# A change to a kernel

A Trainium2 kernel in raw Bass. Each change is traced through the code before it is run; then its result is given, and at the end why.

## The inputs

From the reference program:

~~~python
D_MODEL = 2048
BATCH = 1
SEQ = 256
DEPTH = 1
CHUNK = 64
LEFT_CHUNKS = 8
BAND = LEFT_CHUNKS + 1
MIX_WIDTH = D_MODEL
ATTN_WIDTH = MIX_WIDTH // 2
POOL_WIDTH = MIX_WIDTH - ATTN_WIDTH
HEAD_DIM = 128
N_HEADS = ATTN_WIDTH // HEAD_DIM
REL_CLIP = 128
POOL_WINDOWS = (2, 4, 8, 16)
N_POOL_GROUPS = len(POOL_WINDOWS)
POOL_GROUP = POOL_WIDTH // N_POOL_GROUPS
IN_WIDTH = 3 * ATTN_WIDTH + POOL_WIDTH
D_FF = 5632
CONV_WIDTH = 3
NORM_EPS = 1e-6
DEPTH_2 = 2
Q_BLOCK = 128
N_A = DEPTH_2 // 2
N_B = DEPTH_2 - N_A
RWKV_HEAD = 64
RWKV_HEADS = D_MODEL // RWKV_HEAD
DECAY_LORA = max(32, int(round(1.8 * D_MODEL ** 0.5 / 32)) * 32)
AAA_LORA = max(32, int(round(1.8 * D_MODEL ** 0.5 / 32)) * 32)
GN_EPS = 64e-5
DIFF_HEADS = D_MODEL // 256
DIFF_HEAD_DIM = D_MODEL // DIFF_HEADS // 2
SUBLN_EPS = 1e-5
DEEPNORM_ALPHA = (2.0 * DEPTH_2) ** 0.25
DEEPNORM_BETA = (8.0 * DEPTH_2) ** -0.25
LN_EPS = 1e-5
_drawn_inputs = setup_inputs
def setup_inputs(seed=0):
    out = dict(first_inputs(seed))
    for name, value in second_inputs(seed + 1).items():
        if name != "x":
            out[name + "_2"] = value
    return out
def setup_inputs(seed=0):
    import zlib
    import numpy as np
    out = dict(_drawn_inputs(seed))
    spreads = {}
    factors = {'pre_mix_g': 2.82,
     'rel_bias': 3.571,
     'pool_scale': 2.963,
     'post_mix_g': 2.988,
     'pre_ffn_g': 3.003,
     'conv_b': 5.853,
     'post_ffn_g': 4.209,
     'a_w1_2': 60.31,
     'a_w2_2': 58.872,
     'a_k_k_2': 200.0,
     'a_k_a_2': 4.022,
     'a_gn_g_2': 50.032,
     'a_gn_b_2': 200.0,
     'b_subln_g_2': 8.0,
     'ln_b_2': 3.824}
    for name, (base, spread) in spreads.items():
        noise = np.random.default_rng([zlib.crc32(name.encode()), seed]).standard_normal(out[name].shape)
        drawn = base * np.exp(spread * noise) if base else spread * noise
        out[name] = __import__('jax').numpy.asarray(drawn.astype(out[name].dtype))
    for name, factor in factors.items():
        out[name] = (out[name] * factor).astype(out[name].dtype)
    return out
~~~

## The kernel

This version passes the check below. Parts that the changes do not touch are left out, as marked.

~~~python
import math
from contextlib import ExitStack
import numpy as np
import concourse.bass as bass
from concourse import mybir
F32 = mybir.dt.float32
F32R = mybir.dt.float32r
ALU = mybir.AluOpType
ACT = mybir.ActivationFunctionType
AX = mybir.AxisListType
ds = bass.ds
P = 128
T = 256
D = 2048
KD = D // P
# ... lines 16 to 19 left out
CHUNK = 64
NCH = T // CHUNK
# ... lines 22 to 25 left out
GN_EPS = 64e-5
# ... lines 27 to 32 left out
PARAMS = [("pre_mix_g", KD), ("post_mix_g", KD), ("pre_ffn_g", KD), ("post_ffn_g", KD),
          ("pool_scale", HT), ("conv_w", 3 * 2 * KF), ("conv_b", 2 * KF),
          ("a_mu_proj_2", 4 * KD), ("a_mu_lora_2", 2 * KD), ("a_w0_2", KD), ("a_a0_2", KD),
          ("a_k_k_2", KD), ("a_k_a_2", KD), ("a_r_k_2", KD), ("a_gn_g_2", KD), ("a_gn_b_2", KD),
          ("ln_g_2", 2 * KD), ("ln_b_2", 2 * KD), ("b_subln_g_2", 2), ("b_lambda_2", 4)]
COL = {}
_n = 0
for _name, _cols in PARAMS:
# ... lines 41 to 47 stand in the diff
for _name, _cols in CONSTS:
    CCOL[_name] = _n
    _n += _cols
N_CONST = _n
def constants():
    c = np.zeros((P, N_CONST), np.float32)
    def put(name, a):
        c[:, CCOL[name]:CCOL[name] + a.shape[1]] = a
    p = np.arange(P)[:, None]
# ... lines 57 to 63 stand in the diff
    put("pairsel", np.repeat(np.arange(64)[None] // 2 == 15, P, 0))
    put("expand", (np.arange(D)[None] // 64 == p))
    q = [p, p + P]
    seen = [(t // CHUNK) <= (x // CHUNK) for x in q]
    put("band", np.concatenate([np.where(s, 0.0, NEG) for s in seen], 1))
# ... lines 69 to 73 left out
    same = (col // 64) == h
# ... lines 75 to 77 left out
KU = 4
UNIT_COLS = 256
RAW = 8
# ... lines 81 to 84 left out
    def __call__(self, sem, k=1, what=""):
# ... lines 86 to 91 left out
    def total(self, sem, what=""):
# ... lines 93 to 97 left out
        self.c, self.iters, self.per = counts, iters, per
# ... lines 99 to 101 left out
        self.c.reg, self.c.per, self.c.used = i, self.per, set()
# ... lines 103 to 114 left out
def program(nc, h):
    root = ExitStack()
    sems = {}
    def sem(name):
        sems[name] = root.enter_context(nc.semaphore(name))
        return sems[name]
    def sb(scope, name, shape, dt=F32):
        return scope.enter_context(nc.sbuf_tensor(name, shape, dt))
    def dram(name, shape):
        return nc.dram_tensor(name, shape, F32, kind="Internal").ap()
    with root:
# ... lines 126 to 132 stand in the diff
        QUARTER = CF[:, CCOL["quarter"]:CCOL["quarter"] + CHUNK]
        HEADSEL = CF[:, CCOL["headsel"]:CCOL["headsel"] + CHUNK]
        PAIRSEL = CF[:, CCOL["pairsel"]:CCOL["pairsel"] + CHUNK]
        STACK = CF[:, CCOL["stack"]:CCOL["stack"] + CHUNK]
# ... lines 137 to 141 left out
        RAWW = sb(root, "raw_w", [P, RAW, KU, UNIT_COLS])
        WHI = sb(root, "w_hi", [P, SPL, KU, UNIT_COLS], F32R)
        X = sb(root, "x", [P, KD, T])
# ... lines 145 to 151 left out
        with ExitStack() as s1:
# ... lines 153 to 156 left out
            ZQ, ZK, U = (Z[:, n * HT:(n + 1) * HT, :] for n in range(3))
# ... lines 158 to 162 left out
            PA = sb(s1, "pool_a", [P, HT, T])
            PB = sb(s1, "pool_b", [P, HT, T])
# ... lines 165 to 176 left out
        with ExitStack() as s1:
            B2, B2H, B2L = operand_buffer(s1, "ff")
            Y = sb(s1, "y", [P, KD, T])
# ... lines 180 to 185 left out
        V = X
        with ExitStack() as s1:
            K = sb(s1, "k", [P, KD, T])
            RK = sb(s1, "r_kappa", [P, 2, KD, T])
            R, KAP = RK[:, 0, :, :], RK[:, 1, :, :]
            BET = sb(s1, "beta", [P, KD, T])
# ... lines 192 to 214 left out
            with ExitStack() as s2:
                G4 = sb(s2, "silu_g", [P, KD, T])
                with ExitStack() as s3:
                    LT, TT = (sb(s3, n, [P, 2, CHUNK // 2, CHUNK // 2]) for n in ("lt_blocks", "inverse"))
                BON = sb(s2, "bonus", [P, KD, T])
# ... lines 220 to 227 stand in the diff
            FOUR_PAIRS = [b[:, 2 * n:2 * n + 2, :] for b in (HT3, HT3B) for n in range(2)]
        with ExitStack() as s1:
            C4, C4H, C4L = operand_buffer(s1, "wkv_out")
# ... lines 231 to 250 left out
        BANKS = root.enter_context(nc.psum_tensor("acc", [P, 4, 2 * T], F32))
        ACC = [BANKS[:, i, :] for i in range(4)]
        AUX = [root.enter_context(nc.psum_tensor(f"aux{i}", [P, 512], F32)) for i in range(4)]
        loaded, const_in = sem("params_loaded"), sem("consts_loaded")
        x_in = [sem(f"x_loaded{q}") for q in range(4)]
        side = sem("side_loaded")
        pool_w_in, pool_mix_ready = sem("pool_w_loaded"), sem("pool_mix_ready")
        landed = [sem(f"raw_landed{i}") for i in range(RAW)]
        hi_made = sem("hi_made")
        lo_made = sem("lo_made")
        unit_done = sem("unit_done")
# ... lines 262 to 289 left out
        rows_out, bon_wide, bon_done = sem("bonus_rows_out"), sem("bonus_wide"), sem("bonus_done")
# ... lines 291 to 304 left out
        t_zero, cross_zero, s_read = sem("t_zeroed"), sem("cross_zeroed"), sem("wkv_s_read")
        v_done, vc_ready, w_done, ws_ready = sem("v_tok_turned"), sem("v_tok_ready"), sem("wkv_w_done"), sem("wkv_xw_ready")
# ... lines 307 to 315 stand in the diff
        dist_in, lam_prod, lam_sum, lam_exp = sem("dist_loaded"), sem("lam_products"), sem("lam_sum"), sem("lam_exp")
        d_scored, d_read, d_max, d_exp, d_probs = sem("diff_scored"), sem("diff_scores_read"), sem("diff_maxed"), sem("diff_exp"), sem("diff_probs")
        d_turned, d_pt, d_pv, o_out = sem("diff_turned"), sem("diff_probs_t"), sem("diff_pv"), sem("diff_o")
        o_sum, o_var, o_rstd, o_wide = sem("o_sum"), sem("o_var"), sem("o_rstd"), sem("o_rstd_wide")
# ... lines 320 to 327 stand in the diff
        GROUPS = [(0, 16), (16, 16), (32, 12)]
        W1S = RAWW[:, 0:3, :, :].rearrange("p a b c -> p (a b c)").rearrange("p (w k n) -> p w k n", w=2, k=KD)
        W2S = RAWW[0:LORA + 1, 4:8, :, :].rearrange("p a b c -> p (a b c)").rearrange("p (w n) -> p w n", w=2)
        H = CHUNK // 2
        UNITS = 8 * (8 + 4 + 4)
        for _, tiles in GROUPS:
            UNITS += 8 * (tiles // 2 + 4)
        OPERANDS = 4 + 8 + 8 + 4
        WOVEN = [(0, B3, R), (2, A3, V), (3, B3, G4)]
# ... lines 337 to 353 left out
        DEPTH_W_O = (2, 3, 0, 1)
        def heads_at(n, table, later=0):
            return [h_ for h_, at_ in enumerate(table) if at_ + later == n]
        def diff_steps(n, first, per=4, over=8):
            return [h_ for h_ in range(over) if first + per * h_ == n]
        WIDE_AT = [38, 41, 44, 47, 55, 57, 59, 61]
        GATE_AT = [42, 46, 50, 54, 59, 61, 65, 68]
        BEFORE_Q = ALL_TILES + 2 * KD + 8
# ... lines 362 to 367 stand in the diff
        STEPS = [(g, c) for g in range(4) for c in range(NCH)]
        def part(x, h, f, c):
            return x[64 * h:64 * h + 64, f, c * CHUNK:(c + 1) * CHUNK]
        @block.sync
        def _(sp):
            seen = Counts(sp)
            def weights(iters, at, ku=KU, kt0=0, by_depth=0):
                if by_depth:
                    for n in range(8):
                        w, col = at(0, n % 2)
                        sp.wait_ge(unit_done, seen(unit_done))
                        sp.dma_start(RAWW[:, n, :, :], w.rearrange("(k p) n -> p k n", p=P)[:, n // 2 * ku:(n // 2 + 1) * ku, ds(col, UNIT_COLS)])\
                          .then_inc(landed[n], 16)
                    iters -= 1
                if not iters:
                    return
                with seen.loop(iters, {unit_done: RAW}) as i:
                    for b in range(2):
                        w, col = at(i, b)
                        col = col + by_depth
                        wk = w.rearrange("(k p) n -> p k n", p=P)
                        for q in range(4):
                            u = 4 * b + q
                            sp.wait_ge(unit_done, seen(unit_done))
                            sp.dma_start(RAWW[:, u, 0:ku, :],
                                         wk[:, kt0 + q * ku:kt0 + (q + 1) * ku, ds(col, UNIT_COLS)])\
                              .then_inc(landed[u], 16)
            sp.dma_start(PV[:, :], h["params"]).then_inc(loaded, 16)
# ... lines 396 to 426 left out
            def load_t(n):
# ... lines 428 to 430 left out
                for hh in range(2):
                    for b in range(2):
                        at = 64 * hh + H * b
                        sp.dma_start(TB[at:at + H, m, :, H * b:H * b + H], src[c, hh, b, :, 4 * g:4 * g + 4, :])\
                          .then_inc(t_loaded[m], 16)
            def store_lt(f):
                sp.wait_ge(lt_ready, f + 1)
                dst = lt_dram[8 * f:8 * f + 8].rearrange("(c h) b s t -> h b s c t", h=2)
                for hh in range(2):
                    for b in range(2):
                        at = 64 * hh + H * b
                        sp.dma_start(dst[hh, b], (XS, US)[f % 2][at:at + H, :, H * b:H * b + H]).then_inc(lt_stored[f % 2], 16)
            def woven_weights(n):
                s_, i, b, q = WOVEN[n // 32][0], n % 32 // 8, n // 4 % 2, n % 4
# ... lines 445 to 448 left out
                else:
                    sp.wait_ge(unit_done, RAW + UNITS + (n - 4 if 8 <= n < 24 else n - 8) + 1)
                wk = h["a_w_in_2"][0, s_].rearrange("(k p) n -> p k n", p=P)
                sp.dma_start(RAWW[:, slot_of(n), :, :], wk[:, q * KU:(q + 1) * KU, i * 512 + b * 256:i * 512 + b * 256 + UNIT_COLS])\
                  .then_inc(landed[slot_of(n)], 16)
            def lora_weights_1():
                sp.wait_ge(unit_done, RAW + UNITS + 4)
                for w, n in enumerate(("a_w1_2", "a_a1_2")):
                    sp.dma_start(W1S[:, w, :, :], h[n][0].rearrange("(k p) n -> p k n", p=P)).then_inc(lora_in, 16)
            def lora_weights_2():
                sp.wait_ge(unit_done, RAW + UNITS + 12)
# ... lines 460 to 474 left out
            seen(unit_done, NW)
            sp.wait_ge(inverted, 1)
            sp.dma_start(t_dram, TT[:, :, :, :]).then_inc(t_stored, 16)
            sp.wait_ge(t_zero, 1)
# ... lines 479 to 491 stand in the diff
            weights(4, lambda i, b: (h["w_k_shared_2"], i * 512 + b * 256), by_depth=512)
            for i in range(4):
                weights(1, lambda i_, b: (h["w_v_shared_2"], i * 512 + b * 256), by_depth=512)
            weights(8, lambda i, b: (h["b_w_qg_2"][0], i * 512 + b * 256))
            weights(4, lambda i, b: (h["b_w_out_2"][0], i * 512 + b * 256), by_depth=512)
            out = h["out"].rearrange("(k p) t -> p k t", p=P)
            for q in range(4):
                sp.wait_ge(xn_ready, 8 + 2 * (q + 1))
                sp.dma_start(out[:, 4 * q:4 * q + 4, :], X[:, 4 * q:4 * q + 4, :]).then_inc(stored, 16)
            sp.wait_ge(stored, 64)
        @block.gpsimd
        def _(pool):
            seen = Counts(pool)
            pool.sem_inc(unit_done, RAW)
# ... lines 506 to 509 left out
            def link(ins):
                ins.then_inc(gstep, 1)
                pool.wait_ge(gstep, seen(gstep))
            pool.wait_ge(z_ready, 4)
            src, dst, first = U, PA, 0
            for n, w in enumerate(POOL_WINDOWS):
# ... lines 516 to 518 left out
                src, dst, first = dst, (PB if dst is PA else PA), first + 2
            pool.wait_ge(side, 3 * 16)
            for g in range(4):
                W = (PA, PB)[g % 2][:, 2 * g:2 * g + 2, :]
                link(pool.tensor_tensor(W, W, INVC[:, g:g + 1, :].broadcast_to([P, 2, T]), ALU.mult))
                pool.tensor_tensor(W, W, U[:, 2 * g:2 * g + 2, :], ALU.subtract).then_inc(pooled, 1)
# ... lines 525 to 530 left out
            pool.wait_ge(unit_done, RAW + UNITS + 64)
# ... lines 532 to 535 left out
            pool.wait_ge(unit_done, RAW + UNITS + NW)
            for m in range(2):
# ... lines 538 to 546 stand in the diff
            def unit(op, b, q, slot, ku=KU):
                if q == 0:
                    pe.wait_ge(acc_free, seen(acc_free, 2))
                for k in range(ku):
                    kt = q * ku + k
                    first, last = kt == 0, kt == 4 * ku - 1
# ... lines 553 to 557 left out
                mm.then_inc(unit_done, 1)
# ... lines 559 to 561 left out
            def first_body(op, gates, after={}, depth=(0, 1, 2, 3), between=None):
                for x, q in enumerate(depth):
                    for pr in range(2):
                        if 2 * x + pr == 7 and between is not None:
                            between()
                        pe.wait_ge(*gates[2 * x + pr])
                        for b in range(2):
                            if pr == 0:
                                pe.wait_ge(lo_made, seen(lo_made))
                            if x + pr == 0:
                                pe.wait_ge(acc_free, seen(acc_free, 2))
                            for k in (2 * pr, 2 * pr + 1):
                                kt, first, last = 4 * q + k, x + k == 0, x + k == 6
                                for f in range(2):
                                    pe.matmul(ACC[2 * b + f], WHI[:, (2 * x + b) % 4, k, f * P:(f + 1) * P],
                                              op[:, kt, :, :].rearrange("p h t -> p (h t)"), start=first, stop=False)
                                for f in range(2):
                                    mm = pe.matmul(ACC[2 * b + f][:, 0:T], WLO[:, 2 * x + b, k, f * P:(f + 1) * P], op[:, kt, 0, :],
                                                   start=False, stop=last)
                            if pr == 1:
                                mm.then_inc(unit_done, 1)
                                if 2 * x + b in after:
                                    after[2 * x + b]()
            def gemm(iters, op, gates, ku=KU, side=None, first=None):
                def body():
                    for b in range(2):
                        for q in range(4):
                            if b == 0 and q < len(gates):
                                pe.wait_ge(*gates[q])
                            pe.wait_ge(lo_made, seen(lo_made))
                            unit(op, b, q, 4 * b + q, ku)
                if side is None:
                    with seen.loop(iters, {lo_made: 8, acc_free: 4}):
                        body()
                    return
                (first or body)()
                for i in range(1, iters):
                    body()
                    side(i - 1)
                pe.wait_ge(acc_free, seen.total(acc_free) + 4)
                side(iters - 1)
# ... lines 603 to 626 left out
            def sum_of(x, bank, ready=None):
                def side(i):
                    if ready is not None:
                        pe.wait_ge(ready, seen(ready, 2))
                    four_sums(bank, x, i, i == 0, i == 3)
                return side
# ... lines 633 to 639 left out
            def quarters(sem_, per):
                base = seen(sem_, 4 * per) - 4 * per
                return [(sem_, base + per * (q + 1)) for q in range(4)]
# ... lines 643 to 706 left out
            gemm(4, B1, [], side=sum_of(SQY, AUX[0], ready=sq_ready),
                 first=lambda: first_body(B1, [(pool_mix_ready, 8)] * 4 + [(mix_ready, 2 * n + 2) for n in range(4)], depth=DEPTH_W_O,
                                          after={n: (lambda n=n: beside_unit(32 + n)) for n in range(8)}))
# ... lines 710 to 747 left out
            def expand(bank, rows, f):
                for h_ in range(2):
                    mm = pe.matmul(bank[64 * h_:64 * h_ + 64, :], IDENT[0:32, 2 * f + h_:2 * f + h_ + 1].broadcast_to([32, CHUNK]), rows,
                                   start=True, stop=True)
                return mm
            def expand_of_four(bank, rows, f):
                at = 32 * (f % 4)
# ... lines 755 to 795 left out
            def halves(bank, n, lhs, rhs, start, stop):
                for i in range(4):
                    for h_ in range(2):
                        mm = pe.matmul(bank[64 * h_:64 * h_ + 64, i * n:(i + 1) * n], lhs(h_, i), rhs(h_, i),
                                       start=(start and i == 0), stop=(stop and i == 3))
                return mm
            def stacked(x):
                return lambda h_, i: x[64 * h_:64 * h_ + 64, i, :]
            def at(x, n):
                g, c = STEPS[n]
                return lambda h_, i: part(x, h_, 4 * g + i, c)
            def pairs(n):
# ... lines 808 to 810 left out
                    pe.wait_ge(rest_out, n)
                halves(ACC[0], P, at(K, n), rho_kappa, True, True)
# ... lines 813 to 831 stand in the diff
                sm = lambda k: stacked(small(m, k))
                inverse = stacked(TB[:, m, :, :])
                y = ACC[3][:, 0:T]
# ... lines 835 to 837 left out
                if c > 0:
                    pe.wait_ge(s_ready, 3 * g + c)
                    mm = halves(AUX[0], CHUNK, at(KAP, n), stacked(S), False, True)
                mm.then_inc(x_done, 1)
# ... lines 842 to 852 stand in the diff
                    halves(AUX[3], CHUNK, sm(KT), sm(VTOK4), True, False)
                pe.wait_ge(us_ready, 2 * n + 1)
                halves(AUX[0], CHUNK, sm(CROSS), stacked(US), True, True).then_inc(w_done, 1)
                if n + 1 < len(STEPS):
                    turns(n + 1)
                pe.wait_ge(ws_ready, n + 1)
                halves(AUX[1], CHUNK, inverse, stacked(XS), True, True).then_inc(u_done, 1)
# ... lines 860 to 865 stand in the diff
                bonus_wide(n)
            pairs(0)
# ... lines 868 to 890 stand in the diff
            first_body(A5, pairs_of(operand))
            gemm(3, A5, [])
# ... lines 893 to 927 left out
            def o_widen(n):
                r, at = n // 4, 32 * (n % 4)
# ... lines 930 to 960 left out
        def _(act):
# ... lines 962 to 965 left out
            def split_unit(u, ku=KU):
                act.wait_ge(landed[u], seen(landed[u], 16))
                act.wait_ge(unit_done, seen(unit_done))
                act.activation(WHI[:, u % 4, 0:ku, :], RAWW[:, u, 0:ku, :], ACT.Copy).then_inc(hi_made, 1)
            def split(b, ku=KU, between=None):
                for q in range(4):
                    if q == 3 and between is not None:
                        between()
                    split_unit(4 * b + q, ku)
            def gemm(iters, evac, pending=None, ku=KU, keep=False, ahead=False, by_depth=False, written_out=False):
# ... lines 976 to 1031 left out
            def adder():
                def evac(i, j0):
                    pass
                evac.per, evac.last = {}, None
                return evac
# ... lines 1037 to 1045 left out
            def operand_hi(ht, hi):
                for j in range(4):
                    act.wait_ge(normed, seen(normed))
                    act.activation(hi[:, 4 * j:4 * j + 4, :], ht[:, j % 2, :, :], ACT.Copy).then_inc(nh_made, 1)
# ... lines 1050 to 1152 left out
                def split(i):
                    act.wait_ge(gated, seen(gated))
                    act.activation(B2H[:, ds(2 * i, 2), :], HG[:, :, :], ACT.Copy).then_inc(gated_hi, 1)
# ... lines 1156 to 1175 left out
            pend = None
            for n, (t0, tiles) in enumerate(GROUPS):
                pend = gemm(tiles // 2, up_evac(n == 0), pending=pend, keep=True, by_depth=(n == 0))
                pend = gemm(4, (copier(), adder(), squarer())[n], pending=pend, ku=tiles // 4, keep=True, written_out=(n == 2))
# ... lines 1180 to 1188 left out
            def mixed_hi_part(hi):
                def side(i, ht=HT3):
# ... lines 1191 to 1213 left out
            pend = gemm(4, with_side(copier(), mixed_hi_part(B3H), {normed: 1}), keep=True, by_depth=True)
# ... lines 1215 to 1278 left out
            for n in range(NW):
# ... lines 1280 to 1308 left out
                if n == 64:
                    act.wait_ge(bonus_sum, KD)
                    act.activation(BONR[:, :], AUX[3][:, 0:T], ACT.Copy).then_inc(rows_out, 1)
            silu(6)
            woven_out(2)
            silu(7)
            w4 = lambda x: x.rearrange("p (i c) -> p i c", i=4)
# ... lines 1316 to 1321 stand in the diff
                act.wait_ge(x_done, n + 1)
                act.activation(XS[:, :, :], w4(AUX[0][:, 0:T]), ACT.Copy).then_inc(xs_ready, 1)
                act.wait_ge(tok_done, n + 1)
                act.activation(small(m, BT), w4(ACC[2][:, 0:T]), ACT.Copy)
                act.activation(small(m, KT), w4(ACC[2][:, T:]), ACT.Copy).then_inc(tok_out, 1)
                act.wait_ge(u_done, 2 * n + 1)
                act.activation(US[:, :, :], w4(AUX[1][:, 0:T]), ACT.Copy).then_inc(us_ready, 1)
                act.wait_ge(u_done, 2 * n + 2)
# ... lines 1330 to 1352 stand in the diff
                rsqrt(bufs[2], bufs[3])
            def gain_and_bias(which, hi=None):
                for p_ in range(8):
# ... lines 1356 to 1361 left out
                    if hi is not None:
                        act.wait_ge(xn_ready, p_ + 1)
                        act.activation(hi[:, 2 * p_:2 * p_ + 2, :], X[:, 2 * p_:2 * p_ + 2, :], ACT.Copy).then_inc(nh_made, 1)
# ... lines 1365 to 1368 left out
            pend = gemm(4, copier(), keep=True, by_depth=True)
            def v_out(i):
                act.wait_ge(unit_done, seen(unit_done, 8, "tile"))
# ... lines 1372 to 1438 left out
        def _(dve):
# ... lines 1440 to 1443 left out
            def link(ins):
                ins.then_inc(dstep, 1)
                dve.wait_ge(dstep, seen(dstep))
            def split_unit(u, ku=KU):
                dve.wait_ge(hi_made, seen(hi_made))
                dve.tensor_tensor(WLO[:, u, 0:ku, :], RAWW[:, u, 0:ku, :],
                                  WHI[:, u % 4, 0:ku, :].bitcast(F32), ALU.subtract)\
                   .then_inc(lo_made, 1)
            def split(b, ku=KU, between=None):
                for q in range(4):
                    if q == 3 and between is not None:
                        between()
                    split_unit(4 * b + q, ku)
            def gemm(iters, evac, pending=None, ku=KU, keep=False, ahead=False, by_depth=False):
                def out(i, j0, units=4):
                    seen(unit_done, units, "tile")
                    seen(acc_free, 2, "tile")
                    evac(i, j0)
                def rest():
                    out(iters - 1, 2)
                    if evac.last:
                        evac.last(iters)
                if by_depth:
                    split(0, ku, between=lambda: out(0, 0, 7))
                    out(0, 2, 1)
                    split(1, ku)
                    out(1, 0)
                    if iters == 2:
                        return rest
                    with seen.loop(iters - 2, {hi_made: 8, (unit_done, "tile"): 8, (acc_free, "tile"): 4,
                                               **evac.per}) as j:
                        split(0, ku)
                        out(j + 1, 2)
                        split(1, ku)
                        out(j + 2, 0)
                    return rest
                if not ahead:
                    split(0, ku)
                if pending is not None:
                    pending()
                split(1, ku)
                out(0, 0)
                with seen.loop(iters - 1, {hi_made: 8, (unit_done, "tile"): 8, (acc_free, "tile"): 4,
                                           **evac.per}) as j:
                    split(0, ku)
                    out(j, 2)
                    split(1, ku)
                    out(j + 1, 0)
                if keep:
                    return rest
                rest()
# ... lines 1495 to 1675 left out
            def adder():
                def evac(i, j0):
                    dve.wait_ge(unit_done, seen(unit_done, 0, "tile"))
                    y = pair_of(Y, i, j0)
                    link(dve.tensor_tensor(y, BANKS[:, j0:j0 + 2, 0:T], y, ALU.add))
                    dve.tensor_tensor(y, BANKS[:, j0:j0 + 2, T:], y, ALU.add).then_inc(acc_free, 2)
                evac.per, evac.last = {dstep: 2}, None
                return evac
# ... lines 1684 to 1752 left out
            pend = gemm(4, beside(K, three_mixes(), {dstep: 1, nh_made: 1, operand: 1}), keep=True, by_depth=True)
            def woven_out(n):
                s_, j = (n - 4) // 32, (n - 4) % 32 // 4
# ... lines 1756 to 1760 left out
            def mix_pair(s_, p):
                dve.wait_ge(x_scaled, 8 * s_ + p + 1)
                c = COL["a_mu_proj_2"] + WOVEN[s_][0] * KD + 2 * p
                for k in range(2):
                    ins = dve.scalar_tensor_tensor(HTP[:, k, 1:], X[:, 2 * p + k, 0:T - 1], PV[:, c + k:c + k + 1],
# ... lines 1766 to 1806 left out
            def inverse_step(s_):
# ... lines 1808 to 1815 left out
                ins = dve.tensor_tensor(part, part, o, ALU.add)
# ... lines 1817 to 1858 left out
            def read_rest(n):
                m = n % 2
                tri_i = TRI_I.unsqueeze(1).broadcast_to([P, 4, CHUNK])
                for k, bank in ((ARK, ACC[0]), (ARB, ACC[1])):
                    ins = dve.tensor_tensor(small(m, k), split_pairs(bank)[:, :, 0, :], tri_i, ALU.mult)
                ins.then_inc(rest_out, 1)
            def step(n):
# ... lines 1866 to 1870 left out
                dve.tensor_tensor(XS[:, :, :], AUX[0][:, 0:T].rearrange("p (i c) -> p i c", i=4), XS[:, :, :], ALU.add).then_inc(ws_ready, 1)
                if more:
                    read_rest(n + 1)
                if c < 3:
# ... lines 1875 to 1881 left out
                        dve.wait_ge(s_read, 3 * g)
                    dve.tensor_tensor(S[:, :, :], ps, GCE[:, 4 * g:4 * g + 4, c:c + 1].broadcast_to([P, 4, CHUNK]), ALU.mult)\
# ... lines 1884 to 1917 stand in the diff
                    x = pair_of(X, i, j0)
                    link(dve.scalar_tensor_tensor(x, x, ALPHA, BANKS[:, j0:j0 + 2, 0:T], ALU.mult, ALU.add))
                    dve.tensor_tensor(x, BANKS[:, j0:j0 + 2, T:], x, ALU.add).then_inc(acc_free, 2)
# ... lines 1921 to 1927 stand in the diff
                dve.wait_ge(acc_free, 4 + tiles)
                partial(AUX[1], mu)
                dve.wait_ge(y_sum, seen(y_sum))
                def low(p_):
                    dve.wait_ge(nh_made, seen(nh_made))
                    dve.tensor_tensor(lo[0][:, 2 * p_:2 * p_ + 2, :], X[:, 2 * p_:2 * p_ + 2, :], lo[1][:, 2 * p_:2 * p_ + 2, :].bitcast(F32),
                                      ALU.subtract).then_inc(operand, 1)
                wide = lambda v, n: v[:, :].unsqueeze(1).broadcast_to([P, n, T])
                link(dve.tensor_scalar(mu[:, :], AUX[1][:, T:], 1.0 / (32 * D), None, ALU.mult))
                for q in range(4):
                    x4 = X[:, 4 * q:4 * q + 4, :]
                    dve.tensor_tensor(x4, x4, wide(mu, 4), ALU.subtract).then_inc(xc_ready, 1)
# ... lines 1940 to 1951 left out
            dve.wait_ge(gn_ready, KD)
            for n in range(2):
                ins = dve.tensor_tensor(LAM[:, n:n + 1], PV[:, bl + 2 * n:bl + 2 * n + 1], PV[:, bl + 2 * n + 1:bl + 2 * n + 2], ALU.mult)
            ins.then_inc(lam_prod, 1)
            pend = gemm(4, joiner(KS5), keep=True, by_depth=True)
# ... lines 1957 to 1980 left out
            def diff_probs(n):
# ... lines 1982 to 1988 left out
                for q in range(2):
                    ins = dve.scalar_tensor_tensor(SS5[:, p, q, :], SS5[:, p, q, :], ST5[:, p, 4 + q:5 + q], SS5[:, p, 2 + q, :],
# ... lines 1991 to 2035 left out
def kernel(**inputs):
# ... lines 2037 to 2046 left out
    rows = x["rel_bias"][0][:, np.clip(distance, -P, P) + P]
# ... lines 2048 to 2054 left out
~~~

## The check

Each version is built for the chip and then run in the instruction-level simulator with its race detector on. The run must end, and the outputs must be finite and agree with the reference within bounds. A version can fail by a data race, a semaphore race, a deadlock, NaN or inf, wrong values, a read of memory that it has not written, or a refusal by the build. The simulator fills memory that was never written with NaN and refuses most reads of bytes that still belong to an earlier tile. The race detector takes semaphore waits and drains, with what follows from them, as order. Queue order serves between TensorE's matmuls and transposes, except in the row-tile case below; on another engine it does not order a compute instruction's write after an earlier compute instruction's read, whatever the distance. It also counts as data races, when nothing orders them, two engines on one PSUM bank and 32-partition quadrant, reads included; two matmuls from different row tiles of one tiling mode into one bank and quadrant; and two Pool instructions in which different Q7 cores both read or both write the same 16 partitions, the cores being counted from each operand's start partition. A wait on an engine's compute instruction covers its earlier compute instructions. Most reads of SBUF or PSUM bytes last written under another tensor's name are refused, padding included.

## Change 1, to the kernel above

~~~diff
--- before.py
+++ after.py
@@ -41,7 +41,7 @@
     COL[_name] = _n
     _n += _cols
 N_PARAM = _n
-CONSTS = [("ident", P), ("ones", P), ("headones", P), ("stack", CHUNK), ("quarter", CHUNK), ("headsel", CHUNK), ("pairsel", CHUNK),
+CONSTS = [("ident", P), ("ones", P), ("centre", P), ("stack", CHUNK), ("quarter", CHUNK), ("headsel", CHUNK), ("pairsel", CHUNK),
           ("band", 2 * T), ("dist", 2 * T), ("invcount", 4 * T), ("scan", T), ("tri", 2 * 2 * CHUNK), ("expand", D)]
 CCOL = {}
 _n = 0
@@ -57,7 +57,7 @@
     t = np.arange(T)[None]
     put("ident", np.eye(P))
     put("ones", np.ones((P, P)))
-    put("headones", (p // 64 == np.arange(P)[None] // 64))
+    put("centre", np.eye(P) - (p // 64 == np.arange(P)[None] // 64) / 64.0)
     put("stack", (p % 64 == np.arange(64)[None]))
     put("quarter", np.repeat(p % 64 < 32, 64, 1))
     put("headsel", (np.arange(64)[None] == 30 + p // 64))
@@ -126,7 +126,7 @@
         PV = sb(root, "params", [P, N_PARAM])
         NFIX = CCOL["band"]
         CF = sb(root, "consts", [P, NFIX + 4 * CHUNK])
-        IDENT, ONES, HEADONES = (CF[:, CCOL[n]:CCOL[n] + P] for n in ("ident", "ones", "headones"))
+        IDENT, ONES, CENTRE = (CF[:, CCOL[n]:CCOL[n] + P] for n in ("ident", "ones", "centre"))
         TRI2 = CF[:, NFIX:NFIX + P]
         TRI_S = CF[:, NFIX + P:NFIX + P + CHUNK]
         TRI_I = CF[:, NFIX + P + CHUNK:]
@@ -220,8 +220,10 @@
                 with ExitStack() as s3:
                     SMALL = sb(s3, "wkv_small", [P, 2, 8, T])
                 with ExitStack() as s3:
-                    GNT = sb(s3, "group_norm_temps", [P, 2, 4, T])
-                    RS4 = sb(s3, "head_rstd", [32, 2, T])
+                    sb(s3, "place_of_small", [P, 2, 8, T])
+                    GSQ = sb(s3, "group_norm_squares", [P, 4, T])
+                    GROWS = sb(s3, "head_rstd_rows", [P, 2, T])
+                    GWIDE = sb(s3, "head_rstd_wide", [P, 4, T])
                 with ExitStack() as s3:
                     sb(s3, "place_of_half_b", [P, KD, T])
                     HT3B = sb(s3, "xs_quarter_b", [P, 4, T])
@@ -307,9 +309,9 @@
         x_done, xs_ready, u_done, us_ready = sem("wkv_x_done"), sem("wkv_x_ready"), sem("wkv_u_done"), sem("wkv_u_ready")
         s_done, s_ready = sem("wkv_s_done"), sem("wkv_s_ready")
         y_done, y_out = sem("wkv_y_done"), sem("wkv_y_out")
-        gn_sum, gn_centred, gn_sq = sem("gn_sum"), sem("gn_centred"), sem("gn_squares")
-        gn_sq_sum, gn_var, gn_rstd = sem("gn_sq_sum"), sem("gn_var"), sem("gn_rstd")
-        gn_wide = sem("gn_rstd_wide")
+        gn_sq, gn_sq_sum, gn_read = sem("gn_squares"), sem("gn_sq_sum"), sem("gn_sums_read")
+        gn_var, gn_rstd = sem("gn_var"), sem("gn_rstd")
+        gn_stored, gn_loaded, gn_wide = sem("gn_rows_stored"), sem("gn_wide_loaded"), sem("gn_rstd_wide")
         gn_out, gn_gated, gn_hi, gn_ready = sem("gn_out"), sem("gn_gated"), sem("gn_hi"), sem("gn_ready")
         xm_ready = sem("ln_over_spread")
         xc_ready, xn_ready = sem("ln_centred"), sem("ln_scaled")
@@ -320,8 +322,6 @@
         o_scaled, o_gated, o_hi, o_ready = sem("o_scaled"), sem("o_gated"), sem("o_hi"), sem("o_ready")
         FIRST_TILES = 2 * KD - 4 + KD + 2 * KF + 3 * KD
         ALL_TILES = FIRST_TILES + 4 * KD
-        def gnt(kind, f):
-            return GNT[:, kind, f % 4, :]
         block = root.enter_context(nc.Block())
         w_in = h["w_in"][0]
         w_up, w_down = h["w_up"][0], h["w_down"][0]
@@ -362,6 +362,7 @@
         def by_chunk(x):
             return x.rearrange("p (c t) -> p c t", c=NCH)
         lt_dram, t_dram, x_dram = dram("lt_scratch", (P, 2, H, H)), dram("t_scratch", (P, 2, H, H)), dram("x_scratch", (P, KD, T))
+        g_dram = dram("head_rstd_scratch", (3, P, T))
         def small(m, n):
             return SMALL[:, m, n, :].rearrange("p (i c) -> p i c", i=4)
         CROSS, AKK, BT, KT, VTOK4, ARK, ARB = range(7)
@@ -479,13 +480,31 @@
             sp.wait_ge(t_stored, 16)
             load_t(0)
             load_t(1)
+            def first_eight(w):
+                for n in range(8):
+                    sp.wait_ge(unit_done, seen(unit_done))
+                    sp.dma_start(RAWW[:, n, :, :], w.rearrange("(k p) n -> p k n", p=P)[:, n // 2 * KU:(n // 2 + 1) * KU,
+                                                                                       n % 2 * UNIT_COLS:(n % 2 + 1) * UNIT_COLS])\
+                      .then_inc(landed[n], 16)
+            def spread_rows(g):
+                sp.wait_ge(gn_rstd, g + 1)
+                sp.dma_start(g_dram[g], GROWS[:, 1, :]).then_inc(gn_stored, 16)
+                sp.wait_ge(gn_stored, 16 * (g + 1))
+                rows = g_dram[g].rearrange("(i r) t -> r i t", r=32)
+                if g:
+                    sp.wait_ge(gn_out, 2 * g)
+                for h_ in range(2):
+                    sp.dma_start(GWIDE[64 * h_:64 * h_ + 64, :, :], rows[h_:h_ + 1].broadcast_to([64, 4, T])).then_inc(gn_loaded, 16)
+            first_eight(h["a_w_out_2"][0])
             for n in range(2, 4 * NCH):
                 sp.wait_ge(y_done, n - 1)
                 load_t(n)
+                if n >= 7 and n % 4 == 3:
+                    spread_rows(n // 4 - 1)
             sp.wait_ge(v_done, 4 * NCH)
             sp.wait_ge(bon_done, KD)
             sp.dma_start(X[:, :, :], x_dram).then_inc(x_back, 16)
-            weights(4, lambda i, b: (h["a_w_out_2"][0], i * 512 + b * 256))
+            weights(3, lambda i, b: (h["a_w_out_2"][0], i * 512 + 512 + b * 256))
             sp.wait_ge(gn_ready, KD)
             sp.dma_start(DIST[:, :, :], h["consts"][:, CCOL["dist"]:CCOL["dist"] + 2 * T].rearrange("p (q t) -> p q t", q=2))\
                 .then_inc(dist_in, 16)
@@ -538,9 +557,10 @@
                 z = pool.memset(small(m, CROSS), 0.0)
             z.then_inc(cross_zero, 1)
             pool.wait_ge(g_ready, 8)
-            for f in range(KD):
-                pool.wait_ge(gn_out, f + 1)
-                pool.tensor_tensor(gnt(1, f), gnt(1, f), G4[:, f, :], ALU.mult).then_inc(gn_gated, 1)
+            for p_ in range(8):
+                pool.wait_ge(gn_out, p_ + 1)
+                y2 = BET[:, 2 * p_:2 * p_ + 2, :]
+                pool.tensor_tensor(y2, y2, G4[:, 2 * p_:2 * p_ + 2, :], ALU.mult).then_inc(gn_gated, 1)
         @block.tensor
         def _(pe):
             seen = Counts(pe)
@@ -813,19 +833,35 @@
                 halves(ACC[1], P, at(BET, n), rho_kappa, True, True).then_inc(prep_done, 1)
             def turns(n):
                 one = lambda h_, i: IDENT[64 * h_:64 * h_ + 64, 64 * h_:64 * h_ + 64]
+                centre = lambda h_, i: CENTRE[64 * h_:64 * h_ + 64, 64 * h_:64 * h_ + 64]
                 if n:
                     pe.wait_ge(tok_out, n)
                 if n > 1:
                     pe.wait_ge(bon_done, n - 1)
                 elif n:
                     pe.wait_ge(vc_ready, n)
-                halves(AUX[2], CHUNK, at(V, n), one, True, True).then_inc(v_done, 1)
+                halves(AUX[2], CHUNK, at(V, n), centre, True, True).then_inc(v_done, 1)
                 halves(ACC[2][:, 0:T], CHUNK, at(BET, n), one, True, False)
                 halves(ACC[2][:, T:], CHUNK, at(K, n), one, False, True).then_inc(tok_done, 1)
             def bonus_wide(n):
                 if n + 1 < len(STEPS):
                     pe.wait_ge(vc_ready, n + 2)
                 expand_of_four(AUX[2][:, T:], BONR, n).then_inc(bon_wide, 1)
+            def head_squares(bank, g):
+                pe.wait_ge(gn_sq, 4 * g + 4)
+                for i in range(4):
+                    mm = pe.matmul(bank[32 * i:32 * i + 32, :], HEADSEL[:, 30:62], GSQ[:, i, :], start=True, stop=True)
+                mm.then_inc(gn_sq_sum, 1)
+            def last_rows_wide():
+                pe.wait_ge(gn_rstd, 4)
+                for i in range(4):
+                    for h_ in range(2):
+                        r = 32 * i + h_
+                        mm = pe.matmul(AUX[i // 2 * 2][64 * h_:64 * h_ + 64, i % 2 * T:(i % 2 + 1) * T],
+                                       IDENT[32 * i:32 * i + 32, r:r + 1].broadcast_to([32, CHUNK]), GROWS[32 * i:32 * i + 32, 1, :],
+                                       start=True, stop=True)
+                    if i % 2:
+                        mm.then_inc(gn_wide, 1)
             def step(n):
                 g, c = STEPS[n]
                 m = n % 2
@@ -842,11 +878,13 @@
                 if n + 1 < len(STEPS):
                     pairs(n + 1)
                 if n:
-                    pe.wait_ge(y_out, n)
+                    pe.wait_ge(gn_sq, n)
                 if c > 0:
                     halves(y, CHUNK, stacked(S), at(R, n), True, False).then_inc(s_read, 1)
                 pe.wait_ge(t_loaded[m], 64 * (n // 2 + 1))
                 pe.wait_ge(xs_ready, n + 1)
+                if c == 1 and g:
+                    pe.wait_ge(gn_read, g)
                 halves(AUX[1], CHUNK, inverse, stacked(XS), True, True).then_inc(u_done, 1)
                 pe.wait_ge(tok_out, n + 1)
                 if c < 3:
@@ -860,6 +898,8 @@
                 pe.wait_ge(us_ready, 2 * n + 2)
                 if c < 3:
                     halves(AUX[3], CHUNK, sm(BT), stacked(US), False, True).then_inc(s_done, 1)
+                if c == 0 and g:
+                    head_squares(AUX[1][:, T:], g - 1)
                 pe.wait_ge(rest_out, n + 1)
                 halves(y, CHUNK, sm(VTOK4), sm(ARK), c == 0, False)
                 halves(y, CHUNK, stacked(US), sm(ARB), False, True).then_inc(y_done, 1)
@@ -868,23 +908,10 @@
             turns(0)
             for n in range(len(STEPS)):
                 step(n)
-            pe.wait_ge(y_out, 4 * NCH)
-            for s_ in range(KD + 2):
-                if s_ < KD:
-                    if s_ >= 2:
-                        pe.wait_ge(gn_centred, s_ - 1)
-                    pe.matmul(AUX[s_ % 2][:, 0:T], HEADONES, BET[:, s_, :], start=True, stop=True).then_inc(gn_sum, 1)
-                if s_ >= 2:
-                    f = s_ - 2
-                    pe.wait_ge(gn_sq, f + 1)
-                    pe.matmul(AUX[2][0:32, 0:T], HEADSEL[:, 30 - 2 * f:62 - 2 * f], gnt(0, f), start=(f == 0), stop=(f == KD - 1))\
-                        .then_inc(gn_sq_sum, 1)
-            pe.wait_ge(gn_rstd, 1)
-            for f in range(KD):
-                if f >= 2:
-                    pe.wait_ge(gn_out, f - 1)
-                expand(AUX[f % 2][:, 0:T], RS4[:, 1, :], f).then_inc(gn_wide, 1)
-            gemm(4, C4, quarters(gn_ready, 4), side=sum_of(X, AUX[1]))
+            pe.wait_ge(gn_sq, 4 * NCH)
+            gemm(4, C4, [], side=sum_of(X, AUX[1]),
+                 first=lambda: first_body(C4, [(gn_ready, 4 * (n // 2 + 1)) for n in range(6)] + [(gn_ready, 14), (gn_ready, 16)],
+                                          after={0: lambda: head_squares(AUX[1][:, 0:T], 3), 2: last_rows_wide}))
             gather(AUX[1], L4[1])
             SQB[0] = L4[0]
             square_sum()
@@ -1316,6 +1343,14 @@
             def v_copy(n):
                 act.wait_ge(v_done, n + 1)
                 act.activation(small(n % 2, VTOK4), w4(AUX[2][:, 0:T]), ACT.Copy).then_inc(vc_ready, 1)
+            def head_rstd(g):
+                act.wait_ge(gn_var, g + 1)
+                if g:
+                    act.wait_ge(gn_loaded, 32 * g)
+                act.activation(GROWS[:, 1, :], GROWS[:, 0, :], ACT.Sqrt).then_inc(gn_rstd, 1)
+            def operand_hi(g):
+                act.wait_ge(gn_gated, 2 * g + 2)
+                act.activation(C4H[:, 4 * g:4 * g + 4, :], BET[:, 4 * g:4 * g + 4, :], ACT.Copy).then_inc(gn_hi, 1)
             def step(n):
                 g, c = STEPS[n]
                 m = n % 2
@@ -1330,23 +1365,32 @@
                 act.activation(US[:, :, :], w4(AUX[1][:, 0:T]), ACT.Copy).then_inc(us_ready, 1)
                 if n + 1 < len(STEPS):
                     v_copy(n + 1)
+                if n % 4 == 0 and n:
+                    act.wait_ge(gn_sq_sum, g)
+                if n == len(STEPS) - 1:
+                    operand_hi(0)
                 act.wait_ge(y_done, n + 1)
                 act.activation(BET[:, 4 * g:4 * g + 4, c * CHUNK:(c + 1) * CHUNK], w4(ACC[3][:, 0:T]), ACT.Copy).then_inc(y_out, 1)
+                act.activation(GSQ[:, :, c * CHUNK:(c + 1) * CHUNK], w4(ACC[3][:, 0:T]), ACT.Square).then_inc(gn_sq, 1)
+                if c == 0 and g:
+                    head_rstd(g - 1)
             v_copy(0)
             for n in range(len(STEPS)):
                 step(n)
-            for f in range(KD):
-                act.wait_ge(gn_centred, f + 1)
-                if f >= 4:
-                    act.wait_ge(gn_sq_sum, f - 3)
-                act.activation(gnt(0, f), BET[:, f, :], ACT.Square).then_inc(gn_sq, 1)
-            split(0)
-            act.wait_ge(gn_var, 1)
-            act.activation(RS4[:, 1, :], RS4[:, 0, :], ACT.Sqrt).then_inc(gn_rstd, 1)
-            for f in range(KD):
-                act.wait_ge(gn_gated, f + 1)
-                act.activation(C4H[:, f, :], gnt(1, f), ACT.Copy).then_inc(gn_hi, 1)
-            pend = gemm(4, adder(), keep=True, ahead=True)
+                if 8 <= n < 12:
+                    split_unit(n - 8)
+            operand_hi(1)
+            operand_hi(2)
+            split_unit(4)
+            head_rstd(3)
+            split_unit(5)
+            split_unit(6)
+            for p_ in (6, 7):
+                act.wait_ge(gn_gated, p_ + 1)
+                act.activation(C4H[:, 2 * p_:2 * p_ + 2, :], BET[:, 2 * p_:2 * p_ + 2, :], ACT.Copy).then_inc(gn_hi, 1)
+                if p_ == 6:
+                    split_unit(7)
+            pend = gemm(4, adder(), keep=True, by_depth=True)
             split(0, between=pend)
             def layer_norm_part(bufs):
                 squares(X, bufs[0], xc_ready)
@@ -1884,34 +1928,52 @@
                        .then_inc(s_ready, 1)
                 dve.wait_ge(bon_wide, n + 1)
                 dve.tensor_tensor(BON[:, n, :], AUX[2][:, T:], V[:, n, :], ALU.mult).then_inc(bon_done, 1)
+                if c == 0 and g:
+                    head_variance(AUX[1][:, T:], g - 1)
+                if c >= 2 and g:
+                    dve.wait_ge(gn_loaded, 32 * g)
+                    head_pair(2 * (g - 1) + c - 2, GWIDE[:, 2 * (c - 2):2 * (c - 2) + 2, :])
+            def head_variance(sums, g):
+                dve.wait_ge(gn_sq_sum, g + 1)
+                dve.tensor_scalar(GROWS[:, 0, :], sums, 1.0 / CHUNK, GN_EPS, ALU.mult, ALU.add).then_inc(gn_read, 1)
+                dve.wait_ge(gn_read, g + 1)
+                dve.reciprocal(GROWS[:, 0, :], GROWS[:, 0, :]).then_inc(gn_var, 1)
+            def head_pair(p_, rstd2):
+                dve.wait_ge(bon_done, 2 * p_ + 2)
+                for k in range(2):
+                    f = 2 * p_ + k
+                    gg = COL["a_gn_g_2"] + f
+                    ins = dve.scalar_tensor_tensor(BET[:, f, :], BET[:, f, :], PV[:, gg:gg + 1], rstd2[:, k, :], ALU.mult, ALU.mult)
+                link(ins)
+                for k in range(2):
+                    f = 2 * p_ + k
+                    gb = COL["a_gn_b_2"] + f
+                    ins = dve.scalar_tensor_tensor(BET[:, f, :], BET[:, f, :], PV[:, gb:gb + 1], BON[:, f, :], ALU.add, ALU.add)
+                ins.then_inc(gn_out, 1)
+            def operand_lo(g, half=None):
+                dve.wait_ge(gn_hi, g + 1 if half is None else 4 + half)
+                a, b = (4 * g, 4 * g + 4) if half is None else (4 * g + 2 * half, 4 * g + 2 * half + 2)
+                dve.tensor_tensor(C4L[:, a:b, :], BET[:, a:b, :], C4H[:, a:b, :].bitcast(F32), ALU.subtract).then_inc(gn_ready, b - a)
             dve.wait_ge(t_stored, 16)
             dve.wait_ge(cross_zero, 1)
             read_pairs(0)
             read_rest(0)
             for n in range(len(STEPS)):
                 step(n)
-            dve.wait_ge(y_out, 4 * NCH)
-            for f in range(KD):
-                dve.wait_ge(gn_sum, f + 1)
-                dve.scalar_tensor_tensor(BET[:, f, :], AUX[f % 2][:, 0:T], -1.0 / CHUNK, BET[:, f, :], ALU.mult, ALU.add)\
-                    .then_inc(gn_centred, 1)
-            dve.wait_ge(gn_sq_sum, KD)
-            link(dve.tensor_scalar(RS4[:, 0, :], AUX[2][0:32, 0:T], 1.0 / CHUNK, GN_EPS, ALU.mult, ALU.add))
-            dve.reciprocal(RS4[:, 0, :], RS4[:, 0, :]).then_inc(gn_var, 1)
-            split(0)
-            for s_ in range(KD + 2):
-                if s_ >= 2:
-                    f = s_ - 2
-                    dve.wait_ge(gn_hi, f + 1)
-                    dve.tensor_tensor(C4L[:, f, :], gnt(1, f), C4H[:, f, :].bitcast(F32), ALU.subtract).then_inc(gn_ready, 1)
-                if s_ < KD:
-                    f = s_
-                    gg, gb = COL["a_gn_g_2"] + f, COL["a_gn_b_2"] + f
-                    dve.wait_ge(gn_wide, f + 1)
-                    if f >= 4:
-                        dve.wait_ge(gn_ready, f - 3)
-                    link(dve.scalar_tensor_tensor(gnt(1, f), BET[:, f, :], PV[:, gg:gg + 1], AUX[f % 2][:, 0:T], ALU.mult, ALU.mult))
-                    dve.scalar_tensor_tensor(gnt(1, f), gnt(1, f), PV[:, gb:gb + 1], BON[:, f, :], ALU.add, ALU.add).then_inc(gn_out, 1)
+                if 8 <= n < 12:
+                    split_unit(n - 8)
+            operand_lo(0)
+            operand_lo(1)
+            head_variance(AUX[1][:, 0:T], 3)
+            operand_lo(2)
+            split_unit(4)
+            for half in range(2):
+                dve.wait_ge(gn_wide, half + 1)
+                head_pair(6 + half, AUX[2 * half][:, :].rearrange("p (k t) -> p k t", k=2))
+                split_unit(5 + half)
+            operand_lo(3, 0)
+            split_unit(7)
+            operand_lo(3, 1)
             def residual():
                 def evac(i, j0):
                     dve.wait_ge(unit_done, seen(unit_done, 0, "tile"))
@@ -1921,7 +1983,7 @@
                 evac.per, evac.last = {dstep: 2}, None
                 return evac
             dve.wait_ge(x_back, 16)
-            pend = gemm(4, residual(), keep=True, ahead=True)
+            pend = gemm(4, residual(), keep=True, by_depth=True)
             split(0, between=pend)
             def layer_norm(which, bufs, tiles, lo=None):
                 sq, mu, ms, rstd = bufs
~~~

### Trace

1. Hunks in order.
- `headones` becomes `centre` (identity minus head-ones/64), same width; view `CENTRE`.
- `GNT`, `RS4` go; `place_of_small`, `GSQ` [P,4,T], `GROWS` [P,2,T], `GWIDE` [P,4,T] come.
- Semaphores: `gn_sum`, `gn_centred` go; `gn_read`, `gn_stored`, `gn_loaded` come. `gnt` goes; `g_dram` (3,P,T) comes.
- SP: `first_eight` into `RAWW`, `spread_rows`, `weights(3)`.
- Pool: gates `BET` pairs in place.
- PE: V turned by `centre`; `head_squares` into `AUX[1]`; `last_rows_wide` into `AUX[0]`, `AUX[2]`; `gn_sq` replaces `y_out`; `gn_read` wait; `first_body` for C4.
- ACT: `head_rstd`, `operand_hi`, Square from `ACC[3]`, early `split_unit`.
- DVE: `head_variance`, `head_pair`, `operand_lo`, early `split_unit`, `by_depth`.

2. Centring. y is linear in `VTOK4`: `US` and `S` are built from it along the value axis, which is the moving columns of `centre`. Centred V gives centred y, and variance is the sum of squares over 64. `BON` still uses raw `V[:, n, :]`. The arithmetic holds.

3. Space and names. The scope grows from 8 KiB plus 2 KiB to 16+4+2+4 = 26 KiB per partition. A sibling scope holds `place_of_half_b` (16 KiB) plus `HT3B` (4 KiB), so bytes 16-20 KiB of `GSQ` lie over `HT3B`, which is used in the projections before the steps. `GSQ` chunk c is written by ACT before `head_squares` reads all four. `head_variance` writes all 128 partitions of `GROWS[:,0]`. C4 starts at the outer scope's base, over `K`, `RK`. `C4H[:, 0:4]` is written at step 15, while group 3 (f 12-15) is in use. `operand_buffer` is left out, so the overlap cannot be placed.

4. `head_squares`. `HEADSEL[:, 30:62]`: column 0 picks partitions 0-63, column 1 picks 64-127, the rest are zero. Output rows 32i and 32i+1 hold sums; others give 1/sqrt(eps), finite. K=128, one row tile, four column tiles. `rows[h_]` of `(i r) t -> r i t` is row 32i+h_, matching `GWIDE[64h.., i, :]`.

5. `AUX[1]` in the steps. At n=4 PE waits `us_ready>=10`, so ACT's read of the second U is complete, then `gn_sq>=4`, then writes `AUX[1][:, T:]`. The earlier `halves` into `AUX[1]` from row tiles 0-63 and 64-127 are complete by the same chain. DVE reads after `gn_sq_sum>=1`. PE's next `AUX[1]` write, n=5, waits `gn_read>=1`; ACT's next read follows `u_done`. At n=8, 12 the values are 2, 3. `gn_read` increments 1..4, DVE waits on each. No bank overlap.

6. `GSQ`, `ACC[3]`. ACT's Square at n=4 overwrites chunk 0 after `act.wait_ge(gn_sq_sum, g)`, g=1. PE's y write waits `gn_sq>=n`, which covers the earlier Copy as well. Closed.

7. `GROWS`. ACT reads `[:,0]` after `gn_var>=g+1`. DVE rewrites `[:,0]` at n=8: is ACT's Sqrt of n=4 done? DVE waited `gn_loaded>=32` at n=6, behind `gn_stored`, behind `gn_rstd>=1`. ACT rewrites `[:,1]` after `gn_loaded>=32g`, so the store has read it. For g=3: DVE waited 96 at n=14, ACT waits 96.

8. SP timing against `gn_loaded`. `spread_rows(0)` stands in SP trip n=7, after `y_done>=6` (step 5 done) and `load_t(7)`. DVE waits `gn_loaded>=32` at the end of its step 6. SP needs `y_done` 6 and `gn_rstd` 1 only, so it arrives. g=1: SP trip 11 waits `gn_rstd>=2` (ACT step 8 needs `gn_loaded>=32`) and `gn_out>=2` (DVE step 7). `load_t(12)` follows, needed at step 12; `gn_loaded` 64 is needed at DVE step 10 and depends on nothing later than step 9. g=2: trip 15, `y_done>=14`, `gn_out>=4`. Waits sit at multiples of 32, and each next pair issues after `gn_out>=2g`, which follows the wait. `gn_stored` has one DMA in flight.

9. `BET` in place. `head_pair(0)` runs at n=6 on f 0,1. ACT's y copies of steps 0-3 are covered through `gn_sq`, `gn_sq_sum`. Pool waits `gn_out>=p_+1`; ACT `gn_gated>=2g+2`; DVE `gn_hi` 1,2,3, then 4,5 for the halves. `gn_ready` runs 4,8,12,14,16, matching the gates 4,4,8,8,12,12,14,16. `operand_hi(0)` at step 15 needs pairs 0,1 only.

10. Weight units. `first_eight` puts depth n//2, column half n%2 in slot n; `first_body` uses slot 2x+b with depth x. Match. `weights(3)` covers columns 512 onward. Units 0-3 split at n=8..11 into `WHI` 0-3. Unit 4 reuses `WHI` 0 after `unit_done` for unit 0: PE needs `lo_made` 0,1, `gn_ready` 4 and `acc_free`, none behind ACT's `split_unit(4)`. PE's `after[0]` gives `gn_sq_sum` 4; DVE: `operand_lo(0,1)`, `head_variance`, `operand_lo(2)`, `split_unit(4)`. ACT: unit 4, `head_rstd(3)` (`gn_rstd` 4), unit 5 (unit 1 done), unit 6 (unit 2 done). PE unit 2 needs `gn_ready` 8; `after[2]` then waits `gn_rstd` 4. No cycle. Unit 7 waits unit 3 and follows `gn_gated` 7, from `gn_wide` 1. DVE's `by_depth` gemm begins with `split(0)`; eight units are already split by hand, the same as the earlier `by_depth` callers would need, and gemm splits 2+4 halves = 24 units, total 32. ACT's gemm is left out. `WLO`'s place is left out, so its early writes cannot be checked against the step buffers.

11. ACC at `first_body`. `pe.wait_ge(gn_sq, 16)` frees `ACC[3]`; `ACC[0..2]` were read under `rest_out` 16 and `tok_out` 16.

12. Last `head_squares` into `AUX[1][:, 0:T]`: `us_ready` 32 and `gn_read` 3 were waited earlier. Closed.

13. `last_rows_wide`, operands. `IDENT[32i:32i+32, r]` and `GROWS[32i:32i+32]` start at 0, 32, 64, 96; outputs at 0, 64. The Trainium skill, TensorE page, allows positions 0/32/64/96. `expand_of_four` uses `at = 32 * (f % 4)`, the same starts.

14. `last_rows_wide`, banks. i=0: bank `AUX[0]`, columns 0:T, row tile 0. i=1: `1 // 2 * 2` = 0, bank `AUX[0]` again, columns T:2T, row tile 32. Both write partitions 0-63 and 64-127, in one mode (K=32, M=64). i=2, 3: `AUX[2]`, row tiles 64 and 96. `AUX` is [P,512] fp32, one bank. Is there a wait between i=0 and i=1? The only wait is `gn_rstd` at the top; `then_inc(gn_wide)` comes after i=1. The Trainium skill, PSUM page, states that different row tiles writing one bank and quadrant collide and that software must synchronise them; disjoint columns do not separate accesses. Queue order does not serve across row tiles of one tiling mode in one bank and quadrant. This is an unordered pair on every schedule.

15. Same function, bank `AUX[2]`: step 15's `bonus_wide(15)` writes `AUX[2][:, T:]` and DVE reads it for `BON[:, 15]`. DVE's `head_variance(3)` follows, with `gn_var` 4 then `gn_rstd` 4, so that read is covered. `AUX[0]` was read under `ws_ready` 16. DVE reads `AUX[0]` while PE writes `AUX[2]`: different banks.

16. Weighing. Counts, slots and the DRAM round trip close; no cycle appears. The places resting on unseen layout (`C4H`, `WLO`, total space) give no finding from printed lines. The one certain fault is step 14: matmuls from row tiles 0 and 32 into `AUX[0]`, same quadrants, nothing between them. The run should reach it after the steps and stop with a PSUM bank race.

Verdict before the run: it fails with a data race (chance of passing: 12 in 100).

### Result

The version failed with a data race.

~~~text
PsumBankConflict: PSUM bank conflict (core 0): PE WRITE(aux0) and the earlier PE WRITE(aux0) both use PSUM bank 4, partitions 0-31, and nothing orders them: the earlier instruction is PE instruction #10039 and engine PE is only synchronized with PE instructions through #10006. PSUM collision: two Tensor Engine matmuls from different row tiles (stationary operands at SBUF partitions 0 and 32, tiling mode 32x64) write the same PSUM bank quadrant (partitions 0-63 and 0-63) without ordering. The PE array runs different row tiles of one tiling mode concurrently; on trn2 this is NRT error 1004 (PSUM_COLLISION) at 4 or more fp32 columns per matmul and silently wrong sums at 1-2 columns.
Prior Instruction I-9461 :  PE Matmult wait:S[gn_rstd]>=4 out=[dt.float32@aux0_set:[[512, 64], [1, 256]]] in=[dt.float32@head_rstd_rows_set+256:[[512, 32], [1, 256]], dt.float32@consts_set:[[896, 32], [0, 64]]] start_tensor_calc=True stop_tensor_calc=True tile_size=(32, 64) tile_position=(0, 0) 
Current Instruction I-9463 :  PE Matmult out=[dt.float32@aux0_set+256:[[512, 64], [1, 256]]] in=[dt.float32@head_rstd_rows_set+16640:[[512, 32], [1, 256]], dt.float32@consts_set+28704:[[896, 32], [0, 64]]] start_tensor_calc=True stop_tensor_calc=True tile_size=(32, 64) tile_position=(32, 0) 
~~~

## Trying a fix

Step 14 found this: in `last_rows_wide`, the matmuls at tile positions (0, 0) and (32, 0) both write `aux0`, PSUM bank 4, unordered. Rows 64 and 96 repeat it in `AUX[2]`. The whole `IDENT` column over all of `GROWS` supplies one row tile and keeps both banks' layout.

~~~diff
--- before.py
+++ after.py
@@ -859,5 +859,5 @@
                         r = 32 * i + h_
                         mm = pe.matmul(AUX[i // 2 * 2][64 * h_:64 * h_ + 64, i % 2 * T:(i % 2 + 1) * T],
-                                       IDENT[32 * i:32 * i + 32, r:r + 1].broadcast_to([32, CHUNK]), GROWS[32 * i:32 * i + 32, 1, :],
+                                       IDENT[:, r:r + 1].broadcast_to([P, CHUNK]), GROWS[:, 1, :],
                                        start=True, stop=True)
                     if i % 2:
~~~

With K=128 all eight matmuls use the one full-height row tile, so queue order serves; the two halves are column tiles on disjoint partitions. Column r of `IDENT` still picks row 32i+h_. The other 127 rows are multiplied by zero, and step 4 shows every row finite, so no NaN enters. No count or space changes. The remaining risk is a fault hidden behind the first one, in the gemm after `first_body` or in left-out layout. Chance of passing: 80 in 100.

The patched version passed the check.

The run confirms that `last_rows_wide` passes with a stationary operand over all 128 partitions, and that no second fault stood behind the first in the simulator; the patched version was not run on a chip. The patch cures the fault. It gives up the overlap of 32-row tiles. A wait between the even and the odd i, on a semaphore that the even i's matmuls raise, would also order each bank.

## Why change 1 failed

The rule comes from the Trainium skill, "PSUM — Partial Sum Buffer": TensorE writes from different row tiles of one tiling mode into one bank and quadrant collide, and software must order them.

Before the change, `expand(AUX[f % 2][:, 0:T], RS4[:, 1, :], f)` read its operands from partitions 0-31 for every f, so all its matmuls shared one row tile and queue order was enough.

A chip would be harmed too (not run): each matmul writes 256 fp32 columns, above the four from which that page gives the error.

The trace in hindsight. The trace's forecast was right, and step 14 decided it.

Step 5 is loose in one sentence: "At n=8, 12 the values are 2, 3". It holds for DVE's wait on `gn_sq_sum` in `head_variance`. PE's `gn_read` wait stands under `c == 1 and g`, so its values 2 and 3 are waited at n=9 and n=13. The step still closes.

Steps 3 and 10 rested on left-out lines: `operand_buffer`, the place of `WLO`, the use of `HT3B`, ACT's `gemm` and the values returned by `seen`. Step 8 did not see the left-out lines of `load_t`. The patched version leaves those lines unchanged and passes, which settles the space total, and these doubts for the simulator only.

To carry over. When a loop of matmuls takes its operands from a start partition that moves with the index, as in `32 * i`, evaluate the output bank and quadrants for each index. Two row tiles of one tiling mode that share a bank and quadrant need a wait or an explicit drain between them, separate banks or quadrants, or operands widened to one row tile, even at disjoint columns.
